# A change to a kernel

A Trainium2 kernel in raw Bass. Each change is traced through the code before it is run; then its result is given, and at the end why.

## The inputs

From the reference program:

~~~python
D_MODEL = 1024
BATCH = 1
SEQ = 256
DEPTH = 2
D_SSM = D_MODEL // 2
SSM_GROUP = 16
SSM_GROUPS = D_SSM // SSM_GROUP
SSM_STATE = 64
DT_MIN = 1e-3
DT_MAX = 1e-1
D_ATTN = D_MODEL - D_SSM
HEAD_DIM = 64
N_HEADS = D_ATTN // HEAD_DIM
MOBA_BLOCK = 256
MOBA_TOPK = 3
Q_CHUNK = 32
REL_BUCKETS = 32
REL_MAX_DIST = 128
CONV_WIDTH = 31
D_CONV = D_MODEL
FFN_HIDDEN = 2816
FFN_CONV_WIDTH = 3
N_EVEN = (DEPTH + 1) // 2
N_ODD = DEPTH // 2
EPS = 1e-6
_first_inputs = first_inputs
_narrow_inputs = first_inputs
GRID_W = 64
CTX_LEN = 256
N_MIXERS = 2
N_MLA = (DEPTH + 1) // 2
N_HYENA = DEPTH // 2
MLA_HEADS = 16
QK_NOPE = 64
QK_ROPE = 32
QK_DIM = QK_NOPE + QK_ROPE
V_HEAD = 64
Q_LORA = 512
KV_LORA = 256
ROPE_THETA = 10000.0
Q_BLOCK = 128
HY_BANDS = 16
HY_POS_DIM = 1 + 2 * HY_BANDS
HY_FILTER_HIDDEN = 64
HY_DECAY_SLOW = math.log(100.0) / 1.5
HY_DECAY_FAST = math.log(100.0) / 0.3
HY_FILTER_INIT = 0.02
D_FF = 2816
F32 = jnp.float32
_drawn_inputs = setup_inputs
def setup_inputs(seed=0):
    out = dict(first_inputs(seed))
    for name, value in second_inputs(seed + 1).items():
        if name != "x":
            out[name + "_2"] = value
    return out
def setup_inputs(seed=0):
    import zlib
    import numpy as np
    out = dict(_drawn_inputs(seed))
    spreads = {}
    factors = {'ctx_2': 8.0,
     'c_ctx_2': 8.0,
     'mod_b_2': 8.0,
     'norm_mix_g_2': 8.0,
     'norm_ffn_g_2': 22.964,
     'mla_w_dq_2': 8.0,
     'mla_g_q_2': 8.0,
     'mla_w_uq_2': 8.0,
     'mla_w_dkv_2': 6.514,
     'mla_g_kv_2': 8.0,
     'mla_w_uk_2': 8.0,
     'mla_w_uv_2': 6.418,
     'mla_w_o_2': 6.906,
     'hy_b_in_2': 8.0,
     'hy_conv_b_2': 8.0,
     'hy_f_b1_2': 4.041,
     'hy_f_freq1_2': 8.0,
     'hy_f_b2_2': 3.249,
     'hy_f_freq2_2': 8.0,
     'hy_decay_2': 4.539,
     'hy_b_out_2': 64.0,
     'ffn_conv_b_2': 61.019}
    for name, (base, spread) in spreads.items():
        noise = np.random.default_rng([zlib.crc32(name.encode()), seed]).standard_normal(out[name].shape)
        drawn = base * np.exp(spread * noise) if base else spread * noise
        out[name] = jnp.asarray(drawn.astype(out[name].dtype))
    for name, factor in factors.items():
        out[name] = (out[name] * factor).astype(out[name].dtype)
    return out
~~~

## The kernel

This version passes the check below. Parts that the changes do not touch are left out, as marked.

~~~python
import math
from contextlib import ExitStack
import numpy as np
import concourse.bass as bass
from concourse import mybir
F32 = mybir.dt.float32
F32R = mybir.dt.float32r
BF16 = mybir.dt.bfloat16
ALU = mybir.AluOpType
ACT = mybir.ActivationFunctionType
AX_X = mybir.AxisListType.X
P = 128
T = 256
D = 1024
DT = D // P
# ... lines 16 to 25 left out
TAPS = 31
PE_TAPS = (8, 8, 8, 16)
# ... lines 28 to 46 left out
MOD_COLS = 384
MOD_BLOCKS = 6 * D // MOD_COLS
MOD_SLOTS = 6
PM_COLS = D
PM_FIRST = 16
# ... lines 52 to 55 left out
def consts():
# ... lines 57 to 64 left out
    turn = np.zeros((P, P), np.float32)
# ... lines 66 to 115 left out
                yield tiled(f[part][256 * c:256 * c + 256]) if part == "down" else columns_of(f[part], c, 256)
# ... lines 117 to 150 left out
    out["ctx_t"] = tiled(w["ctx_2"][0].T).reshape(P, -1)
# ... lines 152 to 167 left out
        self.sem, self.n = sem, 0
# ... lines 169 to 172 left out
def build(nc, A, out):
    with ExitStack() as ctx:
# ... lines 175 to 177 left out
        def sem(name):
            if name not in names:
                names[name] = ctx.enter_context(nc.semaphore(name))
            return names[name]
# ... lines 182 to 193 left out
        mod = sb("mod", [P, 5, 56])
        mod_rows = sb("mod_rows", [56, P])
# ... lines 196 to 204 left out
        def at(off, *shape):
            n = int(np.prod(shape))
            assert off + n <= ARENA, (off, shape)
            v = arena[:, off:off + n]
            if len(shape) == 2:
                v = v.rearrange("p (a b) -> p a b", a=shape[0])
            if len(shape) == 3:
                v = v.rearrange("p (a b c) -> p a b c", a=shape[0], b=shape[1])
            return v
# ... lines 214 to 218 left out
        FREE = ffn0 + 4 * 512
# ... lines 220 to 256 left out
        rope_cos, rope_sin, turn_w = at(1280, T), at(1536, T), at(1792, P)
        c_q = at(6144, QL // P, T)
        c_kv = at(7168, KVL // P, 2, T)
        ctx_t = at(FREE + 2048, DT, T)
# ... lines 261 to 280 left out
        hy_fwd, hy_bwd = at(15360, D), at(16384, D)
# ... lines 282 to 286 left out
        def kv_part(v):
            return v[:, 0:4, :].rearrange("p (a b) c -> p a b c", a=2)
        x_sum, x_first, x_std, x_rstd = small[:, 16:20], small[:, 20:22], small[:, 22:24], small[:, 24:26]
# ... lines 290 to 298 stand in the diff
        def turned(n, k):
            return half((0, 1, 2 if n else 7, 7 if n else 5)[k // 2], k % 2)
        def x_at(v, t, fh):
# ... lines 302 to 305 left out
        Q = {}
# ... lines 307 to 311 left out
        LAST_FFN = 3
        MB = {1: 0, 4: MOD_BLOCKS}
# ... lines 314 to 317 left out
        mod_landed = [sem(f"mod_landed{i}") for i in range(MOD_SLOTS)]
# ... lines 319 to 333 left out
        DIAG = [2 * sum(PE_TAPS[:p]) for p in range(5)]
# ... lines 335 to 379 left out
        LAYER_NORM, BOTH, FINAL, FINAL_2 = 3, 5, 8, 14
# ... lines 381 to 400 left out
        def _(sp):
            def load(q, i=None):
                s = q % SLOTS
                more = 0 if i is None else 6 * i
                if q >= SLOTS:
                    sp.wait_ge(hi_done, q - SLOTS + 1 + more)
                    sp.wait_ge(lo_done, q - SLOTS + 1 + more)
                src = A["stream"][bass.ds(q + more, 1)].rearrange("o p n -> (o p) n")
                sp.dma_start(raw[s][:], src).then_inc(raw_landed[s], 16)
            def load_mod(m, i=None):
                more = 0 if i is None else 6 * i
                buf, landed, _, n = MOD_HALF[m]
                sp.wait_ge(sem("mod_used"), MOD_SLOTS + m - n + 1 + more)
                src = A["mod_stream"][bass.ds(m + more, 1)].rearrange("o p (k n) -> (o p) k n", k=DT // 2)
                sp.dma_start(buf, src).then_inc(landed, 16)
            def load_later(m0, m1):
                for m in range(m0, m1):
                    if m >= LATER_SLOTS:
                        sp.wait_ge(sem("later_used"), m - LATER_SLOTS + 1)
                    sp.dma_start(later_w[m % LATER_SLOTS], A["mod_later"][m]).then_inc(sem(f"later_landed{m % LATER_SLOTS}"), 16)
# ... lines 421 to 423 left out
            def load_ffn(f, b0):
# ... lines 425 to 427 left out
                with sp.Fori(0, 5) as i:
                    for e in range(2):
                        for j in range(3):
                            load(q + 2 + 3 * e + j, i)
                            if b0 is not None:
                                if e == j == 0:
                                    sp.wait_ge(sem("h_ready"), H[FFN_NORM[f] + 1])
# ... lines 435 to 439 left out
            def load_pm(m):
                buf, landed, _ = PM_PIECE[m]
                first = 0 if m < PM_FIRST else PM_FIRST
                n = PM_LATE if first else PM_SLOTS
                if m >= first + n:
                    sp.wait_ge(sem("pm_used"), m - n + 1)
                sp.dma_start(buf, A["mod_pe"][m]).then_inc(landed, 16)
            def load_bias(h):
                if h >= 4:
                    sp.wait_ge(sem("scores_used"), h - 3)
# ... lines 450 to 456 left out
            sp.wait_ge(sem("pm_used"), PM_FIRST)
            load_plain("ab_in", 2, 6)
            sp.wait_ge(sem("h_ready"), H[1])
# ... lines 460 to 464 left out
            sp.wait_ge(hi_done, Q["ab_out"] + 2)
            sp.wait_ge(lo_done, Q["ab_out"] + 2)
# ... lines 467 to 471 left out
            sp.wait_ge(sem("pm_used"), PM_PIECES)
            for c in range(2, 4):
                load(Q["ab_out"] + c)
            load_ffn(0, MB[1])
# ... lines 476 to 482 left out
            load_plain("cm_out", 0, 1)
            load_later(20, 27)
            load_plain("cm_out", 1, 3)
            load_later(27, 48)
            load_plain("cm_out", 3)
            load_ffn(1, MB[4])
# ... lines 489 to 496 stand in the diff
                load_plain(name)
            sp.wait_ge(sem("mla_scores"), 2 * MH)
            sp.dma_start(pos, A["hy_z"]).then_inc(sem("hy_net_landed"), 16)
            sp.dma_start(hy_w[0], A["hy_f_w1_2"][0]).then_inc(sem("hy_net_landed"), 16)
            sp.dma_start(hy_w[1], A["hy_f_w2_2"][0]).then_inc(sem("hy_net_landed"), 16)
            for i, n in enumerate(("hy_f_b1_2", "hy_f_freq1_2", "hy_f_b2_2", "hy_f_freq2_2")):
                sp.dma_start(hy_cols[0:HY_HID, i:i + 1], A[n].rearrange("a k -> k a")).then_inc(sem("hy_net_landed"), 16)
            load_ffn(2, None)
            for n, dst in (("dft", dft), ("idft", idft)):
                sp.dma_start(dst, A[n].rearrange("p (a b t) -> p a b t", a=2, b=2)).then_inc(sem("hy_landed"), 16)
            sp.dma_start(hy_cols[:, 4:6], A["hy_negt"]).then_inc(sem("hy_landed"), 16)
            sp.dma_start(decay, A["hy_decay_2"][0].partition_broadcast(P)).then_inc(sem("hy_landed"), 16)
            load_plain("hy_in", 0, 3)
            sp.wait_ge(sem("x_std"), 2 * TOKEN.index(12) + 2)
            sp.dma_start(sq[0:HY_HID].rearrange("p a b -> p (a b)"), A["hy_f_w3_2"][0]).then_inc(sem("hy_w3_landed"), 16)
# ... lines 512 to 514 left out
            for p, (t, fh) in enumerate(BY_TOKENS):
                sp.wait_ge(sem("x_ready"), 4 * X_VERSION["out"] + p + 1)
                sp.dma_start(x_at(out, t, fh), x_at(x, t, fh)).then_inc(sem("stored"), 16)
            sp.wait_ge(sem("stored"), 64)
        @block.gpsimd
        def _(pool):
# ... lines 521 to 533 left out
            pool.wait_ge(sem("mod_turned"), 2 * MOD_BLOCKS)
# ... lines 535 to 537 left out
        def _(act):
            nxt = [0]
            def hi(q, i=None):
                s = q % SLOTS
                act.wait_ge(raw_landed[s], LANDED[q] + (0 if i is None else 32 * i))
                if q >= SLOTS:
                    act.wait_ge(chunk_done, q - SLOTS + 1 + (0 if i is None else 6 * i))
                nc.scalar.activation(w_hi[s][:], raw[s][:], ACT.Copy).then_inc(hi_done, 1)
# ... lines 546 to 571 left out
            def x_upper(n):
                v, i = NORMS[n], TURNED.index(n)
                if n == 0:
                    act.wait_ge(sem("gates_known"), 1)
                for k in range(DT):
                    if k % 4 == 0:
                        act.wait_ge(sem("x_turned"), 4 * i + 3 + k // 4)
                    by = dict(scale=gains[:, n % 2, k:k + 1], bias=mod[:, v["l"], v["sh"] + k:v["sh"] + k + 1])
                    nc.scalar.activation(hf[:, k, :], turned(n, k), ACT.Identity, **by).then_inc(sem("full_ready"), 1)
                    if k % 2:
                        nc.scalar.activation(v["parts"][0][:, k, :], turned(n, k), ACT.Identity, **by).then_inc(sem("upper_ready"), 1)
            def store_rows(i):
                l, n, b = ROWS[i]
                act.wait_ge(sem("rows_turned"), i + 1)
                if i:
                    act.wait_ge(sem("row_stored"), 16 * i)
                nc.scalar.activation(mod_rows[0:n, :], bank[b][0:n, 0:P], ACT.Copy).then_inc(sem("rows_copied"), 1)
                act.wait_ge(sem("rows_copied"), i + 1)
# ... lines 590 to 597 stand in the diff
            def norm_upper(n):
                v = NORMS[n]
                for k in range(v["kt"]):
                    act.wait_ge(sem("scaled"), 2 * SCALES[n] + k + 1)
                    if v["l"] is None:
                        ins = nc.scalar.activation(v["parts"][0][:, k, :], hf[:, k, :], ACT.Copy)
                    else:
                        ins = nc.scalar.activation(v["parts"][0][:, k, :], hf[:, k, :], ACT.Identity,
                                                   bias=mod[:, v["l"], v["sh"] + k:v["sh"] + k + 1])
# ... lines 607 to 614 left out
            def projection_norm(name, n, late=False, gate=None, aux=None):
                hi_upto(Q[name] + 3)
                hi_upto(Q[name] + 4)
                for j in range(4):
                    if j == 2:
                        if late:
                            later_copy(5)
                        hi_upto(Q[name] + 5)
                    act.wait_ge(sem("x_ready"), 4 * X_VERSION[n] + j + 1)
# ... lines 624 to 630 stand in the diff
                hi_upto(Q[name] + 6)
            act.dma_start(par[:], A["par"]).then_inc(sem("par_landed"), 16)
            act.dma_start(x[:], A["x_t"].rearrange("p (k t) -> p k t", k=2)).then_inc(sem("x_landed"), 16)
            act.dma_start(c_raw, A["ssm_c"].rearrange("p (e j c) -> p e j c", e=2, j=ST)).then_inc(sem("c_landed"), 16)
            act.dma_start(b_turned, A["ssm_b"].rearrange("p (e t s) -> p e t s", e=2, t=UT)).then_inc(sem("b_landed"), 16)
            act.dma_start(ident[:], A["ident"]).then_inc(sem("ident_landed"), 16)
# ... lines 637 to 645 left out
            def pm_copy(g):
# ... lines 647 to 649 left out
                nc.scalar.activation(pm_acc[g % 2], half(PM_SUM[g], 0), ACT.Copy).then_inc(sem("pm_copied"), 1)
# ... lines 651 to 660 left out
            for c in range(8):
# ... lines 662 to 665 left out
                if what < 3:
                    dst = (u_t, q_t, k_t)[what][:, 2 * part:2 * part + 2, :]
                else:
                    dst = v_tok[:, :, part * 256:part * 256 + 256]
                if c == 0:
                    act.wait_ge(sem("pm_used"), PM_FIRST)
                nc.scalar.activation(dst, src, ACT.Copy).then_inc(bank_free, 1)
# ... lines 673 to 680 left out
            def probs_copy(h):
                act.wait_ge(sem("probs_turned"), h + 1)
                nc.scalar.activation(pT[h % 2], bank[6][:].rearrange("p (a b) -> p a b", a=2), ACT.Copy).then_inc(sem("probs_t"), 1)
            def head_copy(h):
                act.wait_ge(sem("head_done"), h + 1)
                r = 64 * (h % 2)
                nc.scalar.activation(q_t[r:r + 64, h // 2, :], bank[7][r:r + 64, 0:T], ACT.Copy).then_inc(sem("att_out"), 1)
# ... lines 688 to 703 left out
            for n in range(UT):
                act.wait_ge(sem("y_ready"), n + 1)
                nc.scalar.activation(u_t[:, n, :], u_t[:, n, :], ACT.Gelu_apprx_tanh).then_inc(sem("gelu_done"), 1)
                if n % 2:
                    act.wait_ge(sem("gelu_done"), n + 1)
                    nc.scalar.activation(tiles_of(a_hi, n // 2), tiles_of(u_t, n // 2), ACT.Copy).then_inc(sem("part_hi"), 1)
            probs(HEADS - 1)
            act.wait_ge(sem("att_out"), 4)
            nc.scalar.activation(tiles_of(h_hi, 2), tiles_of(q_t, 0), ACT.Copy).then_inc(sem("part_hi"), 1)
# ... lines 713 to 715 left out
            for n in range(UT):
                c0 = COL["ssm_glu_b"] + n
# ... lines 718 to 721 left out
            for p in range(2):
                act.wait_ge(sem("ssm_out"), p + 1)
                nc.scalar.activation(tiles_of(h_hi, p), tiles_of(glu_sig, p), ACT.Copy).then_inc(sem("part_hi"), 1)
            head_copy(HEADS - 1)
            act.wait_ge(sem("att_out"), HEADS)
            nc.scalar.activation(tiles_of(h_hi, 3), tiles_of(q_t, 1), ACT.Copy).then_inc(sem("part_hi"), 1)
# ... lines 728 to 733 left out
            def ffn(f):
                last, two = f == LAST_FFN, f >= 2
                q0, wb, wu, bb, bu_ = ffn_columns(f)
                center = 1 if two else 2
                done = f * (FT // 2)
                def step(s, q, i=None):
                    more = 0 if i is None else 6 * i
                    steps = done + s
                    act.wait_ge(chunk_done, q + 1 + more)
                    for e in range(2):
                        ins = nc.scalar.activation(gate_c[:, e, :], half(4, e), ACT.Identity,
                                                   scale=par[:, bass.ds(wb[center] + 2 * s + e, 1)],
                                                   bias=par[:, bass.ds(bb + 2 * s + e, 1)])
                    ins.then_inc(sem("tap_ready"), 1)
                    yield
                    if two:
                        act.wait_ge(chunk_done, q + 2 + more)
                        if steps_before(f, s):
                            act.wait_ge(sem("act_ready"), steps)
                        for e in range(2):
                            ins = nc.scalar.activation(up_c[:, e, :], half(5, e), ACT.Identity,
                                                       scale=par[:, bass.ds(wu[center] + 2 * s + e, 1)],
                                                       bias=par[:, bass.ds(bu_ + 2 * s + e, 1)])
                        ins.then_inc(sem("up_tap_ready"), 1)
                    act.wait_ge(sem("conv_done"), steps + 1)
                    nc.scalar.activation(gate_s, gate_c, ACT.Silu).then_inc(sem("silu_ready"), 1)
                    yield
                    act.wait_ge(sem("act_ready"), steps + 1)
                    nc.scalar.activation(slot_hi(q), act_f, ACT.Copy)\
                        .then_inc(sem("act_hi"), 1)
                    yield
# ... lines 765 to 767 left out
                def run(s, q, nq, i=None):
                    g = step(s, q, i)
                    for k in range(3):
                        next(g)
                        if nq + k < NQ or i is not None:
                            hi(nq + k, i)
# ... lines 774 to 781 left out
                if last:
                    turns = 4
                else:
                    turns = 5
                with act.Fori(0, turns) as i:
                    run(2 * i + 1, q0 + 2, q0 + 5, i)
                    run(2 * i + 2, q0 + 5, q0 + 8, i)
                if last:
                    run(9, q0 + 26, q0 + 29)
                    run(10, q0 + 29, q0 + 32)
                nxt[0] = q0 + 35
            ffn(0)
            def later_copy(g):
# ... lines 795 to 797 left out
                nc.scalar.activation(later_acc[g % 2], half(3, 0), ACT.Copy).then_inc(sem("later_copied"), 1)
            norm_x(2)
            x_upper(2)
            for p in range(4):
                q, fill = Q["cm_in"] + 2 * p, FILL["cm_in"] + 2 * p
                hi_upto(q + 3)
# ... lines 804 to 812 stand in the diff
                    c0 = COL["cm_b_in"] + DT + 2 * p + e
                    ins = nc.scalar.activation(sig[:, e, :], half(4 + (fill + 1) % 2, e), ACT.Sigmoid, bias=par[:, c0:c0 + 1])
                ins.then_inc(sem("sig_ready"), 1)
                hi_upto(q + 4)
                for e in range(2):
                    for t in range(PE_TAPS[p]):
                        n, c0 = DIAG[p] + e * PE_TAPS[p] + t, COL["cm_dw_w"] + DT * (TAPS - PE_TAPS[p] + t) + 2 * p + e
                        if n >= DIAGONALS:
                            act.wait_ge(sem("diag_used"), n - DIAGONALS + 1)
                        nc.scalar.activation(diag[n % DIAGONALS], ident[:], ACT.Copy, scale=par[:, c0:c0 + 1]).then_inc(sem("diag_ready"), 1)
                for g in range(5):
                    if 8 * g + 7 in later_pieces(p) or p == 3 and g == 3:
                        later_copy(g)
            for p in range(4):
# ... lines 827 to 832 stand in the diff
                for k in range(2 * p, 2 * p + 2):
# ... lines 834 to 841 stand in the diff
            hi_upto(Q["dkv"])
            act.wait_ge(sem("ctx_landed"), 16)
            for p in range(4):
# ... lines 845 to 847 left out
            def evacuate(name, n, dst):
                fill = FILL[name] + n
                nc.scalar.activation(dst, bank[4 + fill % 2][:].rearrange("p (a b) -> p a b", a=2), ACT.Copy).then_inc(bank_free, 1)
# ... lines 851 to 878 left out
            def evacuate_heads(name, n, dst):
                fill = FILL[name] + n
                for a in range(2):
                    r = slice(64 * a, 64 * a + 64)
                    ins = nc.scalar.activation(dst[a], bank[4 + fill % 2][r, :] if name == "ukv" else
                                               bank[4 + fill % 2][r, :].rearrange("p (a b) -> p a b", a=2), ACT.Copy)
                ins.then_inc(bank_free, 1)
            for c in range(3):
# ... lines 887 to 894 left out
                if c == 0:
                    norm_std(9)
                    square(10, 0)
                    act.wait_ge(sem("k_pe_ready"), 1)
# ... lines 899 to 905 stand in the diff
            def kv_ready(n):
                if n % 8 == 7:
                    act.wait_ge(chunk_done, Q["ukv"] + n // 8 + 1)
# ... lines 909 to 957 left out
            for j, c in enumerate(HY):
# ... lines 959 to 962 left out
                for e in range(2):
                    c0 = COL["hy_b_in_2"] + 2 * c + e
# ... lines 965 to 989 left out
            for p in range(4):
                act.wait_ge(sem("hy_y_ready"), p + 1)
                nc.scalar.activation(tiles_of(h_hi, p), z_c[:, DT + 2 * p:DT + 2 * p + 2, :], ACT.Copy).then_inc(sem("part_hi"), 1)
# ... lines 993 to 996 left out
        def _(dve):
# ... lines 998 to 1000 left out
            nxt = [0]
            def lo(q, i=None):
                s = q % SLOTS
                dve.wait_ge(hi_done, q + 1 + (0 if i is None else 6 * i))
                nc.vector.tensor_tensor(w_lo[s][:], raw[s][:], w_hi[s][:].bitcast(F32), ALU.subtract).then_inc(lo_done, 1)
            def lo_upto(q):
                while nxt[0] <= min(q, NQ - 1):
                    lo(nxt[0])
                    nxt[0] += 1
            nc.vector.memset(ones[:], 1.0)
            nc.vector.memset(eps_2[:], EPS * EPS)
            nc.vector.memset(eps[:], EPS).then_inc(sem("mod_used"), MOD_SLOTS)
            nc.vector.memset(silu_wide, 0.0)
            nc.vector.memset(zeros[:], 0.0).then_inc(sem("const_ready"), 1)
            def mod_block(b, c0, i=None):
# ... lines 1016 to 1024 left out
                last = [None, None]
                for kt in range(DT):
# ... lines 1027 to 1034 left out
                    else:
                        if last[e] is None:
                            dve.wait_ge(sem("mod_used"), MOD_SLOTS + 2 * b + 1 + 6 * per)
                        else:
                            chain_wait(last[e])
                        ins = nc.vector.scalar_tensor_tensor(parts[e], w, c, parts[e], ALU.mult, ALU.add)
                    if kt == DT // 2 - 1:
                        ins.then_inc(sem("mod_used"), 1)
# ... lines 1043 to 1045 left out
                chain_wait(last[1])
                nc.vector.tensor_tensor(parts[0], parts[0], parts[1], ALU.add).then_inc(sem("mod_used"), 1)
# ... lines 1048 to 1117 left out
            for k in range(4):
                m = 1 << k
                for e, p in ((e2, pows[k]), (e1, pows[4 + k])):
# ... lines 1121 to 1126 left out
                    if k < 3 or e is e2:
                        link(ins)
            ins.then_inc(sem("powers_ready"), 1)
            dve.wait_ge(sem("powers_ready"), 1)
            def mod_out(l, b, name, first=0, last=48, src=6):
# ... lines 1132 to 1138 stand in the diff
                bias = par[:, COL["mod_b"] + c0:COL["mod_b"] + c1]
                src = half(6, 0) if g0 == 0 else half(4, 1)
                ins = nc.vector.tensor_tensor(mod[:, 0, c0:c1], src[:, c0:c1], bias, ALU.add)
                if g0 == 0:
                    link(ins)
                else:
                    ins.then_inc(sem("gates_known"), 1)
                    dve.wait_ge(sem("gates_known"), 2)
# ... lines 1147 to 1162 left out
            def x_gains(n):
# ... lines 1164 to 1168 left out
                else:
                    ins.then_inc(sem("gates_known"), 1)
                    dve.wait_ge(sem("gates_known"), 1)
# ... lines 1172 to 1270 left out
            def y_out(n):
                c0 = COL["ssm_d"] + n
# ... lines 1273 to 1315 left out
            def part_lower(n, dst, src, up):
                dve.wait_ge(sem("part_hi"), n)
                nc.vector.tensor_tensor(dst, src, up.bitcast(F32), ALU.subtract).then_inc(sem("part_ready"), 1)
# ... lines 1319 to 1330 left out
            def add_to_x(name, n, gate):
                lo_upto(Q[name] + 3)
                for j, (t, fh) in enumerate(BY_FEATURES):
                    fill = FILL[name] + j
                    if j == 0:
                        dve.wait_ge(sem("gate_landed"), 16 * gate + 16)
                    if t == 0:
                        dve.wait_ge(sem("out_half"), gate + fh + 1)
# ... lines 1339 to 1354 left out
            def ffn(f, l, b0, c0):
                last, two = f == LAST_FFN, f >= 2
                q0, wb, wu, _, _ = ffn_columns(f)
# ... lines 1358 to 1370 left out
                def step(s, q, i=None):
                    more_q = 0 if i is None else 6 * i
                    steps = done + s
                    dve.wait_ge(sem("tap_ready"), steps + 1)
                    taps(gate_c, 4, wb, s).then_inc(sem("conv_done"), 1)
                    yield
                    value = bank[5][:].rearrange("p (a b) -> p a b", a=2)
                    if two:
                        dve.wait_ge(sem("up_tap_ready"), (f - 2) * (FT // 2) + s + 1)
                        taps(up_c, 5, wu, s).then_inc(sem("up_done"), 1)
                        value = up_c
                        dve.wait_ge(sem("up_done"), (f - 2) * (FT // 2) + s + 1)
                    dve.wait_ge(sem("silu_ready"), steps + 1)
                    dve.wait_ge(chunk_done, q + 2 + more_q)
                    if steps_before(f, s):
                        dve.wait_ge(sem("act_hi"), steps)
                    nc.vector.tensor_tensor(act_f, value, gate_s, ALU.mult).then_inc(sem("act_ready"), 1)
                    yield
                    dve.wait_ge(sem("act_hi"), steps + 1)
                    k = 2 * (((q - q0 + 1) // 3) % 2)
                    nc.vector.tensor_tensor(a_lo[:, k:k + 2, :], act_f, a_hi[:, k:k + 2, :].bitcast(F32), ALU.subtract)\
                        .then_inc(sem("act_lo"), 1)
                    yield
                def run(s, q, nq, i, blocks):
                    g = step(s, q, i)
                    for k in range(3):
                        next(g)
                        if nq + k < NQ or i is not None:
                            lo(nq + k, i)
                        if b0 is not None and k in blocks:
                            mod_block(b0 + blocks[k], c0, i)
                g = step(0, q0)
                next(g)
                lo(q0 + 3)
                next(g)
                lo(q0 + 4)
# ... lines 1407 to 1413 stand in the diff
                    more[0] = per_turn * i
                    run(2 * i + 1, q0 + 2, q0 + 5, i, {0: 0, 2: 1})
                    run(2 * i + 2, q0 + 5, q0 + 8, i, {0: 2})
# ... lines 1417 to 1428 stand in the diff
                for j, (t, fh) in enumerate(BY_TOKENS):
                    if j < 3:
                        dve.wait_ge(sem("down_done"), 3 * f + j + 1)
                    else:
                        dve.wait_ge(chunk_done, q0 + 33)
# ... lines 1434 to 1439 left out
            ffn(0, 0, MB[1], 0)
            def layer(l):
                return [mod[:, l, 8 * i:8 * i + 8] for i in range(6)]
            def columns(name, k=0):
                return par[:, COL[name] + 8 * k:COL[name] + 8 * k + 8]
            def bias_to_x(gate, aux):
                dve.wait_ge(sem("gate_landed"), 16 * gate + 16)
                dve.wait_ge(sem("aux_landed"), 16 * aux + 16)
                row = aux_rows[aux]
                link(nc.vector.tensor_tensor(row, row, gate_rows[gate], ALU.mult))
# ... lines 1450 to 1452 left out
            def final_norm(n, aux):
                dve.wait_ge(sem("aux_landed"), 16 * aux + 16)
                for t in range(2):
                    x_recip(n, t)
# ... lines 1457 to 1463 stand in the diff
            def add_taps(p):
                dve.wait_ge(sem("diag_used"), DIAG[p + 1])
                h_ = hf[:, 2 * p:2 * p + 2, :]
                nc.vector.tensor_tensor(h_, h_, bank[p % 3][:].rearrange("p (a b) -> p a b", a=2), ALU.add).then_inc(sem("conv_out"), 1)
            for p in range(4):
                q, fill = Q["cm_in"] + 2 * p, FILL["cm_in"] + 2 * p
                lo_upto(q + 3)
                dve.wait_ge(sem("sig_ready"), p + 1)
                for e in range(2):
                    k = 2 * p + e
                    c0 = COL["cm_b_in"] + k
                    ins = nc.vector.scalar_tensor_tensor(padded[:, k, TAPS - 1:], half(4 + fill % 2, e), par[:, c0:c0 + 1], sig[:, e, :],
                                                         ALU.add, ALU.mult)
                ins.then_inc(bank_free, 2)
                if p < 3:
                    lo_upto(q + 4)
# ... lines 1480 to 1502 left out
            link(nc.vector.tensor_scalar(mean, bank[6][:, 0:T], 1.0 / D, None, ALU.mult))
# ... lines 1504 to 1506 left out
            norm_rstd(LAYER_NORM)
# ... lines 1508 to 1510 left out
            for p in range(4):
                dve.wait_ge(sem("ln_silu"), p + 1)
# ... lines 1513 to 1518 stand in the diff
            nc.vector.tensor_tensor(mod[:, 3, 0:48], bank[3][:, T:T + 48], bias, ALU.add)
            nc.vector.tensor_tensor(mod[:, 2, 0:16], bank[3][:, T + 64:T + 80], bias[:, 0:16], ALU.add).then_inc(sem("later_out"), 1)
            dve.wait_ge(sem("later_out"), 1)
            norm_x(4)
            lo_upto(Q["cm_out"] + 6)
# ... lines 1524 to 1529 stand in the diff
                lo_upto(Q["dq"] + c + 3)
            lo_upto(Q["dkv"] + 3)
            norm(7)
            lo_upto(Q["dkv"] + 4)
            mod_out(4, 32, "mod_b_2")
            dve.wait_ge(sem("k_turned"), 1)
            dve.wait_ge(sem("rope_landed"), 48)
            link(nc.vector.tensor_tensor(q_p[:, 0, :], bank[2][:, 0:T], rope_sin, ALU.mult))
            link(nc.vector.tensor_tensor(k_pe[:, 1, :], k_pe[:, 1, :], rope_cos, ALU.mult))
            nc.vector.tensor_tensor(k_pe[:, 1, :], k_pe[:, 1, :], q_p[:, 0, :], ALU.add).then_inc(sem("k_pe_ready"), 1)
            for c in range(3):
                lo_upto(Q["uq"] + c + 3)
# ... lines 1542 to 1544 left out
            link(nc.vector.tensor_tensor(q_p, q_raw, rope_cos.unsqueeze(1).broadcast_to([P, 4, T]), ALU.mult))
            for b in range(2):
                dve.wait_ge(sem("q_turned"), b + 1)
                ins = nc.vector.tensor_tensor(q_raw[:, 2 * b:2 * b + 2, :], bank[b][:].rearrange("p (a b) -> p a b", a=2),
                                              rope_sin.unsqueeze(1).broadcast_to([P, 2, T]), ALU.mult)
# ... lines 1550 to 1651 left out
            for c in range(4):
                fill = FILL["hy_y"] + c
                dve.wait_ge(sem("hy_y_done"), c + 1)
                for e in range(2):
                    k = 2 * c + e
                    c0 = COL["hy_d_bias_2"] + k
# ... lines 1658 to 1674 left out
        def _(pe):
            def turn(out_, in_, n=P):
                return nc.tensor.transpose(out_, in_, ident[0:n, 0:n])
# ... lines 1678 to 1687 left out
            def stay_awake(n, dst=3):
                for i in range(n):
                    nc.tensor.matmul(bank[dst][:], zeros[:, 0:P], zeros[:], start=True, stop=True)
            def rows_turn(i):
                l, n, b = ROWS[i]
                if l == 0:
                    pe.wait_ge(sem("both_q_ready"), 1)
# ... lines 1695 to 1701 stand in the diff
                    if t:
                        stay_awake(between, dst)
                    for fh in range(2):
                        pe.wait_ge(sem("x_scaled"), 4 * TURNED.index(n) + 2 * t + fh + 1)
                        for k in range(4 * fh, 4 * fh + 4):
                            ins = turn(turned(n, k)[:, t * P:(t + 1) * P], hf_tok[:, t, k * P:(k + 1) * P])
                        ins.then_inc(sem("x_turned"), 1)
            def mod_turn(b0, blocks, dst=6):
                for b in blocks:
                    pe.wait_ge(sem("mod_used"), MOD_SLOTS + 2 * (b0 + b) + 2)
                    for n in range(3 * b, 3 * b + 3):
                        ins = nc.tensor.matmul(bank[dst][:, n:n + 1], mod_keep[:, n * P:(n + 1) * P], ones[:, 0:1], start=True, stop=True)
                    ins.then_inc(sem("mod_turned"), 1)
            def mod_turn_now(b, column, i=None):
                pe.wait_ge(sem("mod_used"), MOD_SLOTS + 2 * b + 2 + (0 if i is None else 6 * i))
                for n in range(3):
                    ins = nc.tensor.matmul(bank[6][:, bass.ds(column + n, 1)], mod_acc[b % len(mod_acc)][:, 0, n * P:(n + 1) * P],
                                           ones[:, 0:1], start=True, stop=True)
                ins.then_inc(sem("mod_turned"), 1)
# ... lines 1721 to 1745 left out
            def projection(name, staged, between=()):
                order = out_order(name)
                for c in range(4):
                    q, (fh, kh) = Q[name] + c, divmod(c, 2)
                    chunk_ready(q)
                    fills = [FILL[name] + 2 * fh + t for t in range(2)]
                    if kh == 0:
                        for fill in fills:
                            pe.wait_ge(bank_free, fill - 1)
                    places = [(k, t) for t in range(2) for k in range(4)] if kh else [(k, t) for k in range(4) for t in range(2)]
                    for k, t in places:
                        if fh == 0 and t == 0 and k % 2 == 0:
                            pe.wait_ge(staged[0], staged[1][2 * kh + k // 2])
                        tok, i = slice(t * P, (t + 1) * P), order[4 * kh + k]
                        ins = three(bank[4 + fills[t] % 2][:], w_at(q, k, 4, 0, HALF_D), (h_hi[:, i, tok], h_lo[:, i, tok]),
                                    kh == 0 and k == 0, kh == 1 and k == 3, swap=True)
                        if kh and t == 0 and k == 3:
                            ins.then_inc(sem("out_half"), 1)
                    ins.then_inc(chunk_done, 1)
                    for at_, work in between:
                        if at_ == c:
                            work()
# ... lines 1768 to 1773 left out
            def chunk_ready(q, i=None):
                pe.wait_ge(lo_done, q + 1 + (0 if i is None else 6 * i))
# ... lines 1776 to 1806 left out
            def h_of(n):
                return sem("h_ready"), [H[n] + p + 1 for p in range(NORMS[n]["kt"] // 2)]
# ... lines 1809 to 1901 left out
            projection("ab_out", (sem("part_ready"), [a[0], b[0], b[1], a[1]]))
# ... lines 1903 to 1908 left out
            def ffn(f, b0=None):
                q0 = Q[f"ffn{f}"]
# ... lines 1911 to 1940 left out
                def up_gate(s, q, i=None):
                    more = 0 if i is None else 6 * i
                    for j in range(2):
                        chunk_ready(q + j, i)
                        pe.wait_ge((sem("conv_done"), sem("act_ready"))[j], done + s)
                        for n in range(2):
                            for k in range(DT):
                                ins = three(half(4 + j, n), w_at(q + j, k, DT, n * P), (h_hi[:, k, :], h_lo[:, k, :]), k == 0, k == DT - 1)
                        ins.then_inc(chunk_done, 1)
                def down(s, q, i=None, last=False):
                    chunk_ready(q, i)
                    pe.wait_ge(sem("act_lo"), done + s + 1)
                    k0 = 0 if last else 2 * (((q - q0 - 4) // 3) % 2)
                    order = [(k, n) for k in range(2) for n in range(4)]
                    if last:
                        order = [(k, n) for n in range(4) for k in range(2)]
                    for k, n in order:
                        t, fh = BY_TOKENS[n]
                        tok = slice(t * P, (t + 1) * P)
                        ins = three(bank[n][:], w_at(q, k, 2, fh * HALF_D, HALF_D), (a_hi[:, k0 + k, tok], a_lo[:, k0 + k, tok]),
                                    False, last and k == 1, swap=True, skip_group_check=True)
                        if last and k == 1 and n < 3:
                            ins.then_inc(sem("down_done"), 1)
                    ins.then_inc(chunk_done, 1)
# ... lines 1965 to 1971 stand in the diff
                        if b0 is not None and e:
                            mod_turn_now(b0 + 1, 9 * i + 3, i)
# ... lines 1974 to 1982 stand in the diff
                    for ft in range(2):
                        for t in range(2):
# ... lines 1985 to 1997 left out
            def later_turn(g):
                pe.wait_ge(sem("later_copied"), g + 1)
                for i in range(2 if g < 2 else 1):
                    for n in range(2):
                        c = T + 64 * i + 8 * g + n
                        ins = nc.tensor.matmul(bank[3][:, c:c + 7:2], later_acc[g % 2][:, n * P:(n + 1) * P], ident[:, i:P:32],
                                               start=True, stop=True)
                ins.then_inc(sem("later_turned"), 1)
            def later(p):
                for m in later_pieces(p):
                    g, kt = m // 8, m % 8
                    if kt == 0 and g:
                        later_turn(g - 1)
                    pe.wait_ge(sem(f"later_landed{m % LATER_SLOTS}"), 16 * (m // LATER_SLOTS + 1))
                    for i in range(4):
# ... lines 2013 to 2019 stand in the diff
            for p in range(4):
                for c in range(2 * p, 2 * p + 2):
                    feature_chunk(Q["cm_in"] + c, FILL["cm_in"] + c, DT, h_hi, h_lo, staged=None if c else h_of(2))
                if p:
                    conv_taps(p - 1)
                later(p)
                if p == 0:
                    rows_turn(1)
            conv_taps(3)
            later(4)
            for k in range(DT):
                pe.wait_ge(sem("conv_out"), k // 2 + 1)
                ins = nc.tensor.matmul(bank[6][:, 0:T], ones[:], hf[:, k, :], start=(k == 0), stop=(k == DT - 1))
# ... lines 2033 to 2043 stand in the diff
                feature_chunk(Q["dq"] + c, FILL["dq"] + c, DT, h_hi, h_lo, staged=None if c else h_of(BOTH))
                if c == 0:
                    norm_sum(6)
                    mod_turn(MB[4], range(3, 6))
            mod_turn(MB[4], range(6, 11))
            pe.wait_ge(sem("h_ready"), H[7])
            for c in range(2):
# ... lines 2051 to 2059 left out
                if c == 0:
                    norm_sum(7)
                    mod_turn(MB[4], range(11, 14))
            mod_turn(MB[4], range(14, 16))
            pe.wait_ge(bank_free, FILL["dkv"] + 3)
            pe.wait_ge(sem("rope_landed"), 48)
            nc.tensor.matmul(bank[2][:, 0:T], turn_w, k_pe[:, 1, :], start=True, stop=True).then_inc(sem("k_turned"), 1)
# ... lines 2067 to 2073 stand in the diff
            for b in range(2):
                for e in range(2):
                    ins = nc.tensor.matmul(half(b, e), turn_w, q_raw[:, 2 * b + e, :], start=True, stop=True)
# ... lines 2077 to 2188 left out
def kernel(**inputs):
# ... lines 2190 to 2192 left out
    arrays, A = {}, {}
    w = {k: np.asarray(v) for k, v in inputs.items()}
    for name, a in list(laid_out(w).items()) + list(consts().items()):
        a = np.ascontiguousarray(a)
        arrays["in_" + name] = a
        A[name] = nc.dram_tensor("in_" + name, a.shape, mybir.dt.from_np(a.dtype), kind="ExternalInput").ap()
# ... lines 2199 to 2202 left out
~~~

## The check

Each version is built for the chip and then run in the instruction-level simulator with its race detector on. The run must end, and the outputs must be finite and agree with the reference within bounds. A version can fail by a data race, a semaphore race, a deadlock, NaN or inf, wrong values, a read of memory that it has not written, or a refusal by the build. The simulator fills memory that was never written with NaN and refuses most reads of bytes that still belong to an earlier tile.

## Change 1, to the kernel above

~~~diff
--- before.py
+++ after.py
@@ -290,9 +290,11 @@
         sq_rows = [sq[:, 4 * i:4 * i + 4, :].rearrange(flat) for i in range(2)]
         gate_rows = [at(0, D) if i == 2 else at(4096, D) if i == 4 else sq_rows[0] for i in range(8)]
         aux_rows = [at(D, D), sq_rows[1], at(4096 + D, D), sq_rows[1], sq_rows[1]]
-        row_store = nc.dram_tensor("row_store", (4, 56 * P), F32, kind="Internal").ap()
+        row_store = nc.dram_tensor("row_store", (5, 56 * P), F32, kind="Internal").ap()
         both_q = mod[:, 0, 48:56]
-        ROWS = [(0, 56, 0), (1, 48, 7), (3, 48, 6), (4, 48, 6)]
+        ROWS = [(0, 56, 0), (1, 48, 7), (1, 48, 7), (3, 48, 6), (4, 48, 6)]
+        STORED = [0, 0, 1, 2, 3, 3, 4, 4]
+        aux_rows[0], gate_rows[2] = at(FREE, D), at(FREE + D, D)
         bank = [ctx.enter_context(nc.psum_tensor(f"bank{i}", [P, 512], F32)) for i in range(8)]
         def half(b, e):
             return bank[b][:, e * T:(e + 1) * T]
@@ -489,8 +491,9 @@
             for name in ("dq", "dkv"):
                 load_plain(name)
                 if name == "dq":
+                    sp.wait_ge(sem("mod_used"), MOD_SLOTS + 4 * MOD_BLOCKS - 2)
+                    sp.dma_start(ctx_t, A["ctx_t"].rearrange("p (k t) -> p k t", k=DT)).then_inc(sem("ctx_landed"), 16)
                     sp.wait_ge(sem("mod_used"), MOD_SLOTS + 4 * MOD_BLOCKS)
-                    sp.dma_start(ctx_t, A["ctx_t"].rearrange("p (k t) -> p k t", k=DT)).then_inc(sem("ctx_landed"), 16)
                     for n, dst in (("rope_cos", rope_cos), ("rope_sin", rope_sin), ("turn", turn_w)):
                         sp.dma_start(dst, A[n]).then_inc(sem("rope_landed"), 16)
             for name in ("uq", "ukv", "mla_out"):
@@ -590,8 +593,8 @@
                 act.dma_start(row_store[i, 0:n * P].rearrange("(j p) -> j p", p=P), mod_rows[0:n, :]).then_inc(sem("row_stored"), 16)
             def load_gate(i):
                 c = GATES[i][1] * P
-                act.wait_ge(sem("row_stored"), 16 * (i // 2 + 1))
-                act.dma_start(gate_rows[i], row_store[i // 2, c:c + D].partition_broadcast(P)).then_inc(sem("gate_landed"), 16)
+                act.wait_ge(sem("row_stored"), 16 * (STORED[i] + 1))
+                act.dma_start(gate_rows[i], row_store[STORED[i], c:c + D].partition_broadcast(P)).then_inc(sem("gate_landed"), 16)
             def load_aux(i):
                 src = row_store[0, 48 * P:56 * P] if i == 1 else A["rows"][(0, None, 1, 2, 3)[i]]
                 act.dma_start(aux_rows[i], src.partition_broadcast(P)).then_inc(sem("aux_landed"), 16)
@@ -624,7 +627,8 @@
                     x_square(n, j, BY_FEATURES)
                     if j == 1:
                         root_table()
-                load_gate(gate)
+                if gate is not None:
+                    load_gate(gate)
                 if aux is not None:
                     load_aux(aux)
                 x_upper(n)
@@ -804,9 +808,6 @@
                 act.wait_ge(chunk_done, q + 2)
                 if p == 1:
                     store_rows(1)
-                if p == 2:
-                    load_gate(2)
-                    load_aux(0)
                 if p:
                     act.wait_ge(bank_free, fill)
                 for e in range(2):
@@ -827,6 +828,8 @@
                 act.wait_ge(sem("centered"), p + 1)
                 square(LAYER_NORM, p)
             norm_std(LAYER_NORM)
+            load_gate(2)
+            load_aux(0)
             later_copy(4)
             for p in range(4):
                 act.wait_ge(sem("ln_ready"), p + 1)
@@ -834,8 +837,10 @@
                     g, b = COL["cm_ln_g"] + k, COL["cm_ln_b"] + k
                     ins = nc.scalar.activation(hf[:, k, :], hf[:, k, :], ACT.Silu, scale=par[:, g:g + 1], bias=par[:, b:b + 1])
                 ins.then_inc(sem("ln_silu"), 1)
-            projection_norm("cm_out", 4, late=True, gate=3, aux=1)
+            projection_norm("cm_out", 4, late=True, aux=1)
             store_rows(2)
+            store_rows(3)
+            load_gate(3)
             ffn(1)
             norm_x(BOTH)
             x_upper(BOTH)
@@ -899,7 +904,7 @@
                     for a in range(2):
                         act.dma_start(k_head[rotary_rows(a), a::2, :],
                                       k_pe[0:ROPE].rearrange("p a b -> p (a b)").unsqueeze(1).broadcast_to([ROPE, MH // 2, KEYS])).then_inc(sem("k_copied"), 16)
-                    store_rows(3)
+                    store_rows(4)
                 if c == 1:
                     norm_upper(9)
                     latent_norm(10, squared=True)
@@ -1132,7 +1137,7 @@
                 dve.wait_ge(sem("mod_turned"), b)
                 bias = par[:, COL[name] + 48 + first:COL[name] + 48 + last]
                 nc.vector.tensor_tensor(mod[:, l, first:last], bank[src][:, first:last], bias, ALU.add).then_inc(sem("gates_known"), 1)
-                dve.wait_ge(sem("gates_known"), 3 + (l == 4))
+                dve.wait_ge(sem("gates_known"), {(1, 0): 3, (1, 45): 4, (4, 0): 5}[l, first])
             def first_mod_out(g0, g1):
                 dve.wait_ge(sem("pm_turned"), g1)
                 c0, c1 = 8 * g0, 8 * g1
@@ -1407,7 +1412,7 @@
                 next(g)
                 if f == 2:
                     filter_angle(1)
-                turns = 4 if last else 5
+                turns = 4
                 start = chain.n
                 per_turn = (8 if two else 4) + (3 * 7 if b0 is not None else 0)
                 with dve.Fori(0, turns) as i:
@@ -1417,12 +1422,17 @@
                 assert chain.n - start == per_turn, (chain.n - start, per_turn)
                 chain.n = start + turns * per_turn
                 more[0] = 0
-                if last:
-                    run(9, q0 + 26, q0 + 29, None, {})
-                    run(10, q0 + 29, q0 + 32, None, {})
-                nxt[0] = q0 + 35
+                run(9, q0 + 26, q0 + 29, None, {0: 12, 2: 13})
+                g = step(10, q0 + 29)
+                next(g)
+                lo(q0 + 32)
+                next(g)
+                next(g)
                 if b0 is not None:
-                    mod_block(b0 + 15, c0)
+                    mod_block(b0 + 14, c0)
+                nxt[0] = q0 + 33
+                if not last:
+                    lo_upto(q0 + 33)
                 dve.wait_ge(sem("gate_landed"), 16 * (2 * f + 1) + 16)
                 if f == 1:
                     dve.wait_ge(sem("aux_landed"), 32)
@@ -1457,7 +1467,7 @@
                     for fh in range(2):
                         nc.vector.scalar_tensor_tensor(x_at(x, t, fh), x_at(x, t, fh), x_rstd[:, t:t + 1], row_at(aux_rows[aux], fh), ALU.mult, ALU.mult)\
                             .then_inc(sem("x_ready"), 1)
-            mod_out(1, 16, "mod_b")
+            mod_out(1, 15, "mod_b", last=45)
             norm_x(2)
             nc.vector.memset(padded[:, :, 0:TAPS - 1], 0.0)
             wt, bt = COL["cm_dw_w"], COL["cm_dw_b"]
@@ -1513,6 +1523,8 @@
                 link(nc.vector.tensor_copy(tiles_of(h_hi, p), tiles_of(hf, p)))
                 nc.vector.tensor_tensor(tiles_of(h_lo, p), tiles_of(hf, p), tiles_of(h_hi, p).bitcast(F32), ALU.subtract).then_inc(sem("h_ready"), 1)
             bias_to_x(2, 0)
+            mod_block(MB[1] + 15, 0)
+            mod_out(1, 16, "mod_b", first=45)
             add_to_x("cm_out", 4, 2)
             dve.wait_ge(sem("later_turned"), 6)
             bias = par[:, COL["mod_b_2"]:COL["mod_b_2"] + 48]
@@ -1524,6 +1536,7 @@
             ffn(1, 1, MB[4], 8)
             norm_x(BOTH)
             lo_upto(Q["dkv"])
+            mod_block(MB[4] + 15, 8)
             dve.wait_ge(sem("ctx_landed"), 16)
             norm(6)
             for c in range(2):
@@ -1695,7 +1708,7 @@
                 if l == 3:
                     pe.wait_ge(sem("later_out"), 1)
                 else:
-                    pe.wait_ge(sem("gates_known"), (2, 3, None, None, 4)[l])
+                    pe.wait_ge(sem("gates_known"), (2, 3, 4, None, 5)[i])
                 turn(bank[b][0:n, 0:P], mod[:, l, 0:n]).then_inc(sem("rows_turned"), 1)
             def x_turn(n, between=0, dst=3):
                 for t in range(2):
@@ -1965,7 +1978,7 @@
                 first_up_gate(q0, h_of(FFN_NORM[f]))
                 if f == 2:
                     filter_layer(1)
-                with pe.Fori(0, 5) as i:
+                with pe.Fori(0, 4) as i:
                     for e in range(2):
                         s, q = 2 * i + 1 + e, q0 + 2 + 3 * e
                         up_gate(s, q, i)
@@ -1974,9 +1987,17 @@
                         down(s - 1, q + 2, i)
                         if b0 is not None:
                             mod_turn_now(b0 + 2 * e, 9 * i + 6 * e, i)
+                for e in range(2):
+                    s, q = 9 + e, q0 + 26 + 3 * e
+                    up_gate(s, q)
+                    if b0 is not None and e:
+                        mod_turn_now(b0 + 13, 39)
+                    down(s - 1, q + 2)
+                    if b0 is not None and not e:
+                        mod_turn_now(b0 + 12, 36)
                 down(10, q0 + 32, last=True)
                 if b0 is not None:
-                    mod_turn_now(b0 + 15, 45)
+                    mod_turn_now(b0 + 14, 42)
             ffn(0, MB[1])
             def spectrum(sources, s_):
                 for part in range(2):
@@ -2013,7 +2034,7 @@
                         ins = nc.tensor.matmul(half(3, 0)[32 * i:32 * i + 32, :], both_wide[:, kt, :], later_w[m % LATER_SLOTS][:, T * i:T * i + T],
                                                start=(kt == 0), stop=(kt == DT - 1))
                     ins.then_inc(sem("later_used"), 1)
-            stay_awake(20, 5)
+            stay_awake(14, 5)
             x_turn(2, 1, 5)
             stay_awake(5, 5)
             pe.wait_ge(sem("both_ready"), 1)
@@ -2033,11 +2054,11 @@
             ins.then_inc(sem("mean_sum"), 1)
             norm_sum(LAYER_NORM)
             later(5)
-            projection("cm_out", h_of(LAYER_NORM), [(1, lambda: later(6)), (2, lambda: later_turn(5))])
-            rows_turn(2)
+            projection("cm_out", h_of(LAYER_NORM), [(0, lambda: mod_turn_now(MB[1] + 15, 45)), (1, lambda: later(6)), (2, lambda: (later_turn(5), rows_turn(2)))])
+            rows_turn(3)
             ffn(1)
             mod_turn(MB[4], range(0, 3))
-            stay_awake(14, 5)
+            stay_awake(10, 5)
             x_turn(BOTH, 1, 5)
             stay_awake(5, 5)
             for c in range(2):
@@ -2067,7 +2088,7 @@
             for c in range(3):
                 feature_chunk(Q["uq"] + c, FILL["uq"] + 2 * c, QL // P, h_hi, h_lo, staged=None if c else h_of(7))
                 if c == 0:
-                    rows_turn(3)
+                    rows_turn(4)
                 if c < 2:
                     norm_sum(9 + c)
             pe.wait_ge(bank_free, FILL["uq"] + 6)
~~~

### Trace

1. Hunks in order.
 - `row_store` grows to 5 rows. `ROWS` gets a second `(1, 48, 7)`, `STORED` maps gates to rows, and `aux_rows[0]` and `gate_rows[2]` move to `FREE`.
 - sp: `ctx_t` now loads at `mod_used` = MOD_SLOTS + 4*MOD_BLOCKS - 2.
 - ACT: `load_gate` uses `STORED`. `gate` may be None. `load_gate(2)` and `load_aux(0)` move behind `norm_std(LAYER_NORM)`. `store_rows(2)`, `store_rows(3)` and `load_gate(3)` follow `projection_norm("cm_out", ...)`, and the last store becomes `store_rows(4)`.
 - DVE: `gates_known` targets change. Every ffn loop takes 4 turns and then an unrolled tail. Block 15 leaves the ffn, and `mod_out(1, ...)` splits at column 45.
 - PE: `rows_turn` waits by `i`. The loop takes 4 turns with a tail, block 15 is turned inside `projection("cm_out")`, `rows_turn` is renumbered, and `stay_awake` counts shrink.

2. Blocks in the ffn. D is 1024, so MOD_BLOCKS = 6144/384 = 16. PE trips i=0..3 take blocks 3i, 3i+1 and 3i+2 at columns 9i, 9i+3 and 9i+6, so trip 0 fills 0..8, trip 2 fills 18..26 and trip 3 ends at 35. The tail adds 12 at 36, 13 at 39 and 14 at 42, so columns 0..44 are covered. DVE does the same: `{0: 12, 2: 13}` and then `mod_block(b0 + 14, c0)`. `mod_turned` is 15 when `mod_out(1, 15, ...)` waits for 15. These counts agree.

3. Can the tail stall? PE's `up_gate(10)` needs `conv_done` and `act_ready` at done+10 and chunks q0+29 and q0+30. DVE's `run(9, q0 + 26, q0 + 29, ...)` gives the conv, then lo(q0+29), block 12, the act and lo(q0+30). Its third stage waits for `act_hi`, then gives `act_lo`, lo(q0+31) and block 13. PE waits for block 13 after `up_gate(10)`, and DVE needs no PE step from there to get to it. Then lo(q0+32) feeds `down(10, ...)`. Chunk q0+33 follows through `lo_upto(q0 + 33)`, and q0+34 through a later `lo_upto`. In the last ffn `if not last:` stops the extra chunks on DVE. No cycle appears.

4. Do the `gates_known` values fit? `first_mod_out` ends at 2, `mod_out(1, 15)` makes 3, `mod_out(1, 16, first=45)` makes 4 and `mod_out(4, 32)` makes 5. The dict gives 3, 4 and 5. PE waits `(2, 3, 4, None, 5)[i]`, with i=3 being l == 3 on `later_out`. The counts agree.

5. The block 15 handshake in cm_out. DVE runs `bias_to_x(2, 0)`, whose gate ACT has loaded once `row_stored` is 32, then `mod_block(MB[1] + 15, 0)`. PE finishes c=0, and chunk cm_out+0 is already lowered by `lo_upto(q + 4)` at p=2 (cm_in+8). PE then waits for `mod_used` and turns columns 45..47 in `bank[6]`. DVE sees `mod_turned` 16 and goes on to `add_to_x`. No cycle. The earlier contents of `bank[6]` (the mean) were read by DVE before this handshake.

6. What does `rows_turn(1)` read? PE calls it at p == 0 of cm_in. With `ROWS[1] = (1, 48, 7)` the line `turn(bank[b][0:n, 0:P], mod[:, l, 0:n])` reads `mod[:, 1, 0:48]` after `gates_known` 3. At that value the only printed write of layer 1 is `mod_out(1, 15, "mod_b", last=45)`, which writes `mod[:, 1, 0:45]`. Columns 45, 46 and 47 are written by `mod_out(1, 16, "mod_b", first=45)`, which needs `mod_turned` 16, and PE gives that only after c=0 of cm_out. So the transpose reads three columns before their writer. Before the change the same wait covered all 48. The printed DVE memsets are `ones`, `eps_2`, `eps`, `silu_wide`, `zeros` and `padded[:, :, 0:TAPS - 1]`; `mod` is not among them. A fill in an omitted line cannot be excluded, but no printed line shows one.

7. Where would that NaN go? The Trainium skill's tensor engine page gives a transpose as `in.T @ identity`, so column 45 of the input reaches only row 45 of the output, and likewise 46 and 47. `store_rows(1)` copies all 48 rows of `bank[7]` to `mod_rows` and to `row_store[1]`. Gate 3 is remapped to `row_store[2]`, so the bad rows may be unread later. The reads of unwritten bytes, and ACT's copy of NaN, happen all the same.

8. Does `bank[7]` hold the second turn until it is copied? `rows_turn(2)` writes `bank[7][0:48, 0:128]` at c == 2 of cm_out. ACT copies it in `store_rows(2)`, issued after `projection_norm("cm_out", 4, ...)`, which contains `x_upper(4)`. `turned(4, 6)` is `half(7, 0)`, because `7 if n else 5` gives 7. `x_upper` waits for `x_turned`, so `x_turn(4)` has run by then. Its t=0, k=6 turn writes `bank[7][:, 0:128]`. It needs all of x from cm_out, hence comes after c=3 and after `rows_turn(2)`; the PSUM page of the Trainium skill says matmul writes land in issue order. The rows are therefore overwritten with normalised x before the copy.

9. Consequence of step 8: `row_store[2]` holds x data, and `load_gate(3)` broadcasts 1024 values of it as the gate of the second ffn. These are finite but wrong, and ordered through `x_turned`, so this is not a race. It would be wrong values, met when the output is compared.

10. Remaining places. `gate_rows[2]` and `aux_rows[0]` take FREE..FREE+2047 and `ctx_t` takes FREE+2048..FREE+4095, so they are disjoint. Whether a mod slot for pieces 30, 31, 62 or 63 lies there is in omitted lines. The 68 for `ctx_t` is 6 + 2*31, which means block 30 done. `STORED[3]` = 2 makes `load_gate(3)` wait for 48, and `store_rows(3)` is already issued. For `store_rows(4)` the `row_stored` wait is 64, which four stores give.

11. Forecast. Two faults stand. The read of `mod[:, 1, 45:48]` before its first write comes early, on every schedule, when `rows_turn(1)` runs. The overwritten `bank[7]` also holds on every schedule but shows only in the final values. The earlier one ranks first: a read of memory never written. If the check lets those unused NaN rows by, wrong values follow from step 8.

Verdict before the run: it reads memory that it has not written, or goes out of bounds (chance of passing: 3 in 100).

### Result

The version produced NaN or inf.

~~~text
NonfiniteError: bank7 has 384 nan elements, 6.25%
~~~

## Trying a fix

Steps 6 and 7 found it: the message's 384 elements of `bank7` are output rows 45 to 47, 3 x 128, of 48 x 128 = 6144, hence 6.25%. The first layer 1 turn must stop at 45. Step 8's overwritten second turn needs an earlier copy.

~~~diff
--- before.py
+++ after.py
@@ -293,5 +293,5 @@
         row_store = nc.dram_tensor("row_store", (5, 56 * P), F32, kind="Internal").ap()
         both_q = mod[:, 0, 48:56]
-        ROWS = [(0, 56, 0), (1, 48, 7), (1, 48, 7), (3, 48, 6), (4, 48, 6)]
+        ROWS = [(0, 56, 0), (1, 45, 7), (1, 48, 7), (3, 48, 6), (4, 48, 6)]
         STORED = [0, 0, 1, 2, 3, 3, 4, 4]
         aux_rows[0], gate_rows[2] = at(FREE, D), at(FREE + D, D)
@@ -623,4 +623,5 @@
                         if late:
                             later_copy(5)
+                            store_rows(2)
                         hi_upto(Q[name] + 5)
                     act.wait_ge(sem("x_ready"), 4 * X_VERSION[n] + j + 1)
@@ -839,5 +840,4 @@
                 ins.then_inc(sem("ln_silu"), 1)
             projection_norm("cm_out", 4, late=True, aux=1)
-            store_rows(2)
             store_rows(3)
             load_gate(3)
@@ -1536,6 +1536,6 @@
             ffn(1, 1, MB[4], 8)
             norm_x(BOTH)
+            mod_block(MB[4] + 15, 8)
             lo_upto(Q["dkv"])
-            mod_block(MB[4] + 15, 8)
             dve.wait_ge(sem("ctx_landed"), 16)
             norm(6)
~~~

Gate 2 likely needs only columns 16 to 23, so 45 rows suffice. `store_rows(2)` now precedes the statistics that release `x_turn(4)`. Moving `mod_block(MB[4] + 15, 8)` ahead of `lo_upto(Q["dkv"])` removes a likely hidden deadlock: `sp` holds back the `dkv` loads until that block is used. Left-out overlaps in the arena, where pieces of block 15 now live longer, remain the main risk. Chance of passing: 72 in 100.

The patched version passed the check.

The run confirms the three edits, made in four hunks, together; none was tested alone, and the patched version was not run on a chip. The patch cures the NaN: the early turn reads written columns only. `store_rows(2)` now waits inside `projection_norm`, so ACT no longer runs its last two squares and `x_upper(4)` ahead of that copy. The columns of gate 2 and the deadlock rest on left-out lines. Moving the `rope` wait behind both loads might also remove that deadlock.

## Why change 1 failed

The rule is that a read whose result is itself read later must follow the write of every byte that it takes. It rests on the code and on the check's NaN fill. Before the change `mod_out(1, 16, "mod_b")` wrote all 48 columns of layer 1 before `gates_known` 3, the count that `rows_turn(1)` awaits.

A second rule is needed for `bank[7]`: a result must be copied out before the next write to its bytes. Before the change only one `rows_turn` used `bank[7]`, and ACT copied it out at p == 1 of cm_in, ahead of its work for `x_turn(4)`, which writes `bank[7]` too.

On a chip the three rows would hold old SBUF bytes. Gate 3 now takes `row_store[2]`; whether gate 2 reaches rows 45 to 47 of `row_store[1]` depends on `GATES`, which is left out, so harm from this fault alone is unclear.

The trace in hindsight. Step 6 decided it, and step 7 followed the three columns to the right rows. The kind of failure forecast was not the one reported: the result is NaN in `bank7`, not a refused read. It settles step 6's doubt about an unseen fill of `mod`.

Step 11, "Two faults stand", likely undercounts. DVE's `lo_upto(Q["dkv"])` precedes `mod_block(MB[4] + 15, 8)`, while sp waits for `mod_used` at MOD_SLOTS + 64, which that block completes, before `load_plain("dkv")`. That is likely a deadlock, but `load_plain`'s body is left out and no run showed it. It would come before any comparison of values. The patched version puts the block first.

Step 8's overwrite was not run alone either; the patched version copies the rows out before `x_turn(4)` can start. Step 10 left the slot addresses open, and the passing run raised nothing there.

To carry over. When a change postpones the write of part of a buffer, check every reader of that part and the semaphore count it waits for. Also check each queue that waits for the postponed work before supplying what the producer needs first.
